# A change to a kernel

A Trainium2 kernel in raw Bass. Each change is traced through the code before it is run; then its result is given, and at the end why.

## The inputs

From the reference program:

~~~python
D_MODEL = 1024
BATCH = 1
SEQ = 1024
DEPTH = 2
DEC_BATCH = 8
DEC_SEQ = 16
PAST_LEN = 512
CHUNK = 64
N_ATTN_LAYERS = (DEPTH + 1) // 2
N_SSM_LAYERS = DEPTH // 2
EPS = 1e-6
F32 = jnp.float32
A_HEADS = 8
A_KV_HEADS = 2
A_GROUP = A_HEADS // A_KV_HEADS
HEAD_DIM = 64
A_WIDTH = A_HEADS * HEAD_DIM
KV_WIDTH = A_KV_HEADS * HEAD_DIM
WINDOW = 128
BAND_CHUNKS = WINDOW // CHUNK
ROPE_DIM = HEAD_DIM // 4
ROPE_THETA = 500000.0
ATTN_SCALE = HEAD_DIM ** -0.5
WIN_CACHE = min(WINDOW, PAST_LEN)
WIN_PROMPT = min(WINDOW, SEQ)
B_WIDTH = D_MODEL // 2
B_CONV = 3
AB_IN = A_WIDTH + 2 * KV_WIDTH + 3 * B_WIDTH
AB_OUT_IN = A_WIDTH + B_WIDTH
SSM_INNER = 2 * D_MODEL
SSM_HEADDIM = 64
SSM_HEADS = SSM_INNER // SSM_HEADDIM
SSM_GROUPS = 4
SSM_HPG = SSM_HEADS // SSM_GROUPS
SSM_STATE = 128
SSM_CONV = 4
SSM_GN = SSM_GROUPS * SSM_STATE
SSM_CONV_CH = SSM_INNER + 2 * SSM_GN
SSM_IN = 2 * SSM_INNER + 2 * SSM_GN + SSM_HEADS
D_FF = -(-8 * D_MODEL // (3 * 256)) * 256
def setup_inputs(seed: int = 0) -> dict:
    key = jax.random.key(seed)
    ks = jax.random.split(key, 26)
    NA, NS = N_ATTN_LAYERS, N_SSM_LAYERS
    def nrm(k, shape, scale):
        return jax.random.normal(k, shape, F32) * scale
    dt0 = jnp.exp(jax.random.uniform(ks[20], (NS, SSM_HEADS), F32, math.log(1e-3), math.log(1e-1)))
    return {
        'x_prompt': nrm(ks[0], (BATCH, SEQ, D_MODEL), 1.0),
        'x_sample': nrm(ks[1], (DEC_BATCH, DEC_SEQ, D_MODEL), 1.0),
        'cache_attn_k': nrm(ks[2], (NA, DEC_BATCH, WIN_CACHE, A_KV_HEADS, HEAD_DIM), 1.0),
        'cache_attn_v': nrm(ks[3], (NA, DEC_BATCH, WIN_CACHE, A_KV_HEADS, HEAD_DIM), 1.0),
        'state_sconv': nrm(ks[4], (NA, DEC_BATCH, B_CONV - 1, B_WIDTH), 1.0),
        'state_ssm_conv': nrm(ks[5], (NS, DEC_BATCH, SSM_CONV - 1, SSM_CONV_CH), 1.0),
        'state_ssm': nrm(ks[6], (NS, DEC_BATCH, SSM_HEADS, SSM_HEADDIM, SSM_STATE), 0.1),
        'norm_g': 1.0 + nrm(ks[7], (DEPTH, 4, D_MODEL), 0.05),
        'ab_w_in': nrm(ks[8], (NA, D_MODEL, AB_IN), D_MODEL ** -0.5),
        'ab_w_out': nrm(ks[9], (NA, AB_OUT_IN, D_MODEL), AB_OUT_IN ** -0.5),
        'attn_sinks': nrm(ks[10], (NA, A_HEADS), 0.5),
        'sconv_w': nrm(ks[11], (NA, B_CONV, B_WIDTH), B_CONV ** -0.5),
        'ssm_w_in': nrm(ks[12], (NS, D_MODEL, SSM_IN), D_MODEL ** -0.5),
        'ssm_conv_w': nrm(ks[13], (NS, SSM_CONV, SSM_CONV_CH), SSM_CONV ** -0.5),
        'ssm_conv_b': nrm(ks[14], (NS, SSM_CONV_CH), 0.02),
        'ssm_dt_bias': dt0 + jnp.log(-jnp.expm1(-dt0)),
        'ssm_a_log': jnp.log(jax.random.uniform(ks[15], (NS, SSM_HEADS), F32, 1.0, 16.0)),
        'ssm_d': 1.0 + nrm(ks[16], (NS, SSM_HEADS), 0.1),
        'ssm_norm_g': 1.0 + nrm(ks[17], (NS, SSM_INNER), 0.05),
        'ssm_w_out': nrm(ks[18], (NS, SSM_INNER, D_MODEL), SSM_INNER ** -0.5),
        'ffn_w_gate': nrm(ks[19], (DEPTH, D_MODEL, D_FF), D_MODEL ** -0.5),
        'ffn_w_up': nrm(ks[21], (DEPTH, D_MODEL, D_FF), D_MODEL ** -0.5),
        'ffn_w_down': nrm(ks[22], (DEPTH, D_FF, D_MODEL), D_FF ** -0.5),
    }
def setup_inputs(seed=0):
    import zlib
    import numpy as np
    out = dict(_drawn_inputs(seed))
    spreads = {}
    factors = {'attn_sinks': 8.0}
    for name, (base, spread) in spreads.items():
        noise = np.random.default_rng([zlib.crc32(name.encode()), seed]).standard_normal(out[name].shape)
        drawn = base * np.exp(spread * noise) if base else spread * noise
        out[name] = __import__('jax').numpy.asarray(drawn.astype(out[name].dtype))
    for name, factor in factors.items():
        out[name] = (out[name] * factor).astype(out[name].dtype)
    return out
~~~

## The kernel

This version passes the check below. Parts that the changes do not touch are left out, as marked.

~~~python
from contextlib import ExitStack
import numpy as np
import concourse.bass as bass
from concourse import mybir
F32, F16 = mybir.dt.float32, mybir.dt.float16
AF = mybir.ActivationFunctionType
ALU = mybir.AluOpType
AX_X = mybir.AxisListType.X
ds = bass.ds
P = 128
D, SEQ, STREAMS, STEP = 1024, 1024, 8, 16
T = SEQ + STREAMS * STEP
TT = T // P
BLOCKS, BW = 3, T // 3
BT = TT // BLOCKS
KD = D // P
HEADS, GROUP, HD, CHUNK = 8, 4, 64, 64
PAST = 512
ROPE = HD // 4
DFF = 2816
FT = DFF // P
DOWN_K = FT // 2
SG, SHPG, SHD, SN = 4, 8, 64, 128
SHEADS = SG * SHPG
GW = SHPG * SHD
UNIT = KD * P
WSCALE = 64.0
# ... lines 28 to 33 left out
class Core:
    def __init__(self, nc, ctx, segments):
        self.nc, self.ctx = nc, ctx
# ... lines 37 to 39 left out
        for w, _ in segments:
# ... lines 41 to 48 left out
        self.x_stored = self.sem("x_stored")
        self.x_stores = 0
        self.kv_stored = self.sem("kv_stored")
        self.stage_sems = []
    def sbuf(self, name, shape, dtype, ctx=None):
        return (ctx or self.ctx).enter_context(self.nc.sbuf_tensor(name, shape, dtype))
    def psum(self, name, shape, ctx):
        return ctx.enter_context(self.nc.psum_tensor(name, shape, F32))
    def sem(self, name):
        self.stage_sems.append(self.nc.alloc_semaphore(name))
        return self.stage_sems[-1]
# ... lines 60 to 66 left out
    def load_weights(self, sp, u, i=0):
# ... lines 68 to 76 left out
    def split_hi(self, act, u, i=0, acc=None, acc_value=None):
# ... lines 78 to 83 left out
        self.nc.scalar.activation(self.w_hi[:, u % 2, 0:cols], self.w_raw[:, u % 2, 0:cols], AF.Copy,
                                  scale=WSCALE).then_inc(self.w_hi_ready, 1)
    def split_lo(self, dve, u, i=0, acc=None, acc_value=None):
# ... lines 87 to 95 left out
    def weights_split(self, pe, u, i=0):
        pe.wait_ge(self.w_hi_ready, u + 1 + 2 * i)
        pe.wait_ge(self.w_lo_ready, u + 1 + 2 * i)
    def multiply(self, out, u, k_tiles, x_hi, x_lo, k0, cols, first, last, tile_ready=None):
        for k in range(k_tiles):
            if tile_ready is not None:
                tile_ready(k)
            wh = self.w_hi[:, u % 2, k * P:(k + 1) * P]
            wl = self.w_lo[:, u % 2, k * P:(k + 1) * P]
            xh, xl = x_hi[:, k0 + k, cols], x_lo[:, k0 + k, cols]
            self.nc.tensor.matmul(out, wh, xh, start=(first and k == 0), stop=False)
            self.nc.tensor.matmul(out, wh, xl, start=False, stop=False)
            mm = self.nc.tensor.matmul(out, wl, xh, start=False, stop=(last and k == k_tiles - 1))
        return mm
def blk(b):
    return slice(b * BW, (b + 1) * BW)
def run(engine, n, body):
    body(0, True, n == 1)
    if n > 3:
        with engine.Fori(1, n - 1) as i:
            body(i, False, False)
    else:
        for i in range(1, n - 1):
            body(i, False, False)
    if n > 1:
        body(n - 1, False, True)
# ... lines 122 to 129 left out
def split_u(c, eng, split, s, u, i, last, acc, per=BLOCKS):
# ... lines 131 to 135 left out
class Rms:
    def __init__(self, c, ctx, tag, banks, blocks):
        self.c, self.banks = c, banks
        self.nth = {b: n + 1 for n, b in enumerate(blocks)}
        self.sum_ready, self.root_ready, self.inv_ready, self.spread_ready = (
            c.sem(f"{tag}_{x}") for x in ("sum_ready", "root_ready", "inv_ready", "spread_ready"))
        self.root = c.sbuf(tag + "_root", [P, len(blocks), BT], F32, ctx)
        self.inv = c.sbuf(tag + "_inv", [P, len(blocks), BT], F32, ctx)
    def sums(self, pe, b):
        for k, t in enumerate(tiles_of(b)):
            mm = pe.matmul(self.banks[b][:, BW + k:BW + k + 1], self.c.acc[:, t * P:(t + 1) * P],
                           self.c.ones[:, 0:1], start=True, stop=True)
        mm.then_inc(self.sum_ready, 1)
    def roots(self, act, b):
        act.wait_ge(self.sum_ready, self.nth[b])
        self.c.nc.scalar.activation(self.root[:, self.nth[b] - 1, :], self.banks[b][:, BW:BW + BT], AF.Sqrt,
                                    bias=self.c.eps[:, 0:1], scale=MODEL_SCALE).then_inc(self.root_ready, 1)
    def inverses(self, dve, b):
        dve.wait_ge(self.root_ready, self.nth[b])
        n = self.nth[b] - 1
        self.c.nc.vector.reciprocal(self.inv[:, n, :], self.root[:, n, :]).then_inc(self.inv_ready, 1)
    def spread(self, pe, b):
        pe.wait_ge(self.inv_ready, self.nth[b])
        for k in range(BT):
            mm = pe.matmul(self.banks[b][:, k * P:(k + 1) * P],
                           self.inv[:, self.nth[b] - 1, k:k + 1].to_broadcast([P, P]), self.c.ident,
                           start=True, stop=True)
        mm.then_inc(self.spread_ready, 1)
def tiles_of(b):
    return range(BT * b, BT * (b + 1))
class Lead:
    def __init__(self, c, ctx, tag, post, pre, x_in, x_out, banks, bufs, pool_lo=5, early=False, tail=False):
        self.c, self.post, self.pre, self.x_in, self.x_out, self.pool_lo = c, post, pre, x_in, x_out, pool_lo
        self.early, self.tail = early, tail
        blocks = list(range(BLOCKS))
        self.res = [] if not post else RES_EARLY if tail else blocks[len(RES_EARLY):] if early else blocks
        self.squares = SQ_EARLY if tail else [] if not pre else blocks[len(SQ_EARLY):] if early else blocks
        self.pool_x = not pre
        self.xr, self.sq, self.h = bufs
        self.slots = self.xr.shape[1] if post else 0
        self.ring = self.sq.shape[1]
        self.x_loaded = [[c.sem(f"{tag}_x_loaded{b}{k}") for k in range(2)] for b in range(BLOCKS)]
# ... lines 178 to 187 left out
    def x_done(self, engine, tiles):
        if self.pool_x:
            engine.wait_ge(self.x_ready, (tiles + 1) // 2)
            if tiles > 1:
                engine.wait_ge(self.x_pool, tiles // 2)
        else:
            engine.wait_ge(self.x_ready, tiles)
    def load_x(self, sp, n):
        b, half = self.res[n], KD // 2
# ... lines 197 to 201 left out
    def store_x(self, sp, n):
        half = KD // 2
# ... lines 204 to 208 left out
    def sync(self, sp, between=None):
        if not self.post:
            half = KD // 2
            for b in range(BLOCKS):
                for k in range(2):
                    rows = slice(k * half, (k + 1) * half)
                    sp.dma_start(self.c.y[:, rows, blk(b)], self.x_in[:, rows, blk(b)]
                                 ).then_inc(self.x_loaded[b][k], 16)
                between(b)
            return
        for n in range(len(self.res)):
            self.load_x(sp, n)
        for n in range(len(self.res)):
            self.store_x(sp, n)
    def sync_end(self, sp):
        if self.post:
            sp.wait_ge(self.c.x_stored, 16 * self.c.x_stores)
    def tensor(self, pe, work=None):
# ... lines 227 to 257 left out
    def sums(self, pe, b):
        if b in self.squares:
            pe.wait_ge(self.sum_done, (KD - 1) * (self.squares.index(b) + 1))
        self.rms_x.sums(pe, b)
    def tile_ready(self, pe, b):
        def wait(k):
            if k < self.pool_lo:
                pe.wait_ge(self.lo_pool, self.pool_lo * b + k + 1)
            else:
                pe.wait_ge(self.lo_dve, (KD - self.pool_lo) * b + k - self.pool_lo + 1)
        return wait
# ... lines 269 to 282 left out
    def residual(self, dve, b, tiles):
# ... lines 284 to 286 left out
        def scale(j):
            y = c.y[:, j, blk(b)]
            v.scalar_tensor_tensor(y, y, c.gain(*self.post, j), self.rms_y.banks[b][:, 0:BW],
                                   ALU.mult, ALU.mult).then_inc(self.scaled, 1)
# ... lines 291 to 303 left out
    def vector(self, dve, between=None):
# ... lines 305 to 314 left out
        def finish(b):
# ... lines 316 to 325 left out
            for j in range(self.pool_lo, KD):
                dve.wait_ge(self.hi_ready, KD * b + j + 1)
# ... lines 328 to 338 left out
    def square(self, act, b, tiles):
# ... lines 340 to 342 left out
        for j in tiles:
            if self.post and b in self.res:
                self.x_done(act, KD * self.res.index(b) + j + 1)
            elif not self.post:
                act.wait_ge(self.x_loaded[b][2 * j // KD], 16)
            n = (KD - 1) * self.squares.index(b) + j - 1
            if j and n >= self.ring:
                act.wait_ge(self.sum_done, n - self.ring + 1)
            out = self.sq[:, n % self.ring] if j else c.acc[:, blk(b)]
            self.c.nc.scalar.activation(out, c.y[:, j, blk(b)], AF.Square).then_inc(self.sq_ready, 1)
    def scalar(self, act, between=None):
        a, c = self.c.nc.scalar, self.c
        def root(b):
            self.rms_x.roots(act, b)
        def finish(b):
            for j in range(KD):
                act.wait_ge(self.h_ready, KD * b + j + 1)
                a.copy(c.x_hi[:, j, blk(b)], self.h[:, j]).then_inc(self.hi_ready, 1)
        if self.early and self.pre:
            root(0)
        for b in self.res:
            self.rms_y.roots(act, b)
        if self.pre:
            self.in_turn(lambda b, tiles: self.square(act, b, tiles), root, finish, between)
    def add_x_pool(self, pool, b):
        n, c = self.res.index(b), self.c
        for j in range(1, KD, 2):
            pool.wait_ge(self.x_loaded[b][2 * j // KD], 16)
            pool.wait_ge(self.scaled, KD * n + j + 1)
            y = c.y[:, j, blk(b)]
            c.nc.gpsimd.tensor_tensor(y, y, self.xr[:, n % self.slots, j], ALU.add).then_inc(self.x_pool, 1)
    def add_squares(self, pool, b, tiles):
        for j in tiles if b in self.squares else ():
            if j:
                i = self.squares.index(b)
                n = (KD - 1) * i + j - 1
                pool.wait_ge(self.sq_ready, KD * i + j + 1)
                if n:
                    pool.wait_ge(self.sum_done, n)
                acc = self.c.acc[:, blk(b)]
                self.c.nc.gpsimd.tensor_tensor(acc, acc, self.sq[:, n % self.ring], ALU.add).then_inc(self.sum_done, 1)
    def gpsimd(self, pool):
        g, c = self.c.nc.gpsimd, self.c
        def finish(b):
            for j in range(self.pool_lo):
                pool.wait_ge(self.hi_ready, KD * b + j + 1)
                g.tensor_tensor(c.x_lo[:, j, blk(b)], self.h[:, j], c.x_hi[:, j, blk(b)], ALU.subtract
                                ).then_inc(self.lo_pool, 1)
        if self.pre:
            self.in_turn(lambda b, tiles: self.add_squares(pool, b, tiles), lambda b: None, finish)
# ... lines 393 to 398 stand in the diff
    return xr, c.sbuf(tag + "_sq", [P, ring, BW], F32, ctx), c.sbuf(tag + "_h", [P, KD, BW], F32, ctx) if h else None
def stage_qkv(c, a, s):
    nc, n, rot = c.nc, 6, 5
    with ExitStack() as ctx:
        tables = c.sbuf("rope_tables", [P, 2, T], F32, ctx)
        raw = c.sbuf("qkv_raw", [P, 3, BW], F32, ctx)
        part = c.sbuf("rope_parts", [P, 2, 2, BW], F32, ctx)
        bank = [c.psum(f"qkv{b}", [P, 512], ctx) for b in range(3)]
        swapped = [c.psum(f"swapped{b}", [P, 512], ctx) for b in range(3)]
        lead = Lead(c, ctx, "n0_lead", None, (0, 0), a["x"], None, swapped,
                    lead_buffers(c, ctx, "n0", 0), pool_lo=2)
        tables_loaded = c.sem("tables_loaded")
        consts_loaded, eps_set = c.sem("consts_loaded"), c.sem("eps_set")
        acc_ready, raw_ready, swap_ready, v_ready = (c.sem(x) for x in
                                                     ("qkv_acc", "qkv_raw_ready", "qkv_swapped", "v_ready"))
        cos_done, sin_done, rope_done = c.sem("rope_cos"), c.sem("rope_sin"), c.sem("rope_done")
        block = ctx.enter_context(nc.Block())
        def q_parts(j, b):
            lo, hi = b * BW // CHUNK, min((b + 1) * BW, SEQ) // CHUNK
            parts = [(c.q_prompt[:, lo:hi, j, :], 0, (hi - lo) * CHUNK)]
            if b == BLOCKS - 1:
                parts.append((c.q_stream[:, :, j, :], (hi - lo) * CHUNK, BW))
            return parts
        @block.sync
        def _(sp):
# ... lines 424 to 430 left out
            lead.sync(sp, constants_and_weights)
# ... lines 432 to 442 left out
        def _(pe):
# ... lines 444 to 449 left out
            def first_unit(b, part, hook):
                if part == 0:
                    c.multiply(bank[b][:, 0:BW], s, KD, c.x_hi, c.x_lo, 0, blk(b), True, True, hook
                               ).then_inc(acc_ready, 1)
# ... lines 454 to 458 left out
            for j in range(1, n):
                c.weights_split(pe, s + j)
                for b in range(BLOCKS):
                    m = 3 * j + b
                    pe.wait_ge(raw_ready, m - 2)
                    c.multiply(bank[b][:, 0:BW], s + j, KD, c.x_hi, c.x_lo, 0, blk(b), True, True
                               ).then_inc(acc_ready, 1)
# ... lines 466 to 468 left out
        def _(act):
# ... lines 470 to 484 left out
        def _(dve):
# ... lines 486 to 511 left out
        def _(pool):
# ... lines 513 to 522 left out
def stage_mixer(c, a, s):
    nc = c.nc
    scale = HD ** -0.5
# ... lines 526 to 528 left out
    with ExitStack() as ctx:
# ... lines 530 to 545 left out
        v_ready, v_copied, o_ready, out_ready, hi_ready, lo_ready = (
# ... lines 547 to 549 left out
        gate = c.sbuf("gate_c", [P, T], F32, ctx)
# ... lines 551 to 553 left out
        bank = [c.psum(f"cv{b}", [P, 512], ctx) for b in range(2)]
        hist_loaded, zeroed, taps_loaded = c.sem("shist_loaded"), c.sem("shist_zeroed"), c.sem("staps_loaded")
        acc_ready, gate_ready, u_ready, tap_done, gated_ready, gated_hi, gated_lo = (
# ... lines 557 to 565 left out
        def shape(step):
# ... lines 567 to 577 left out
        def _(sp):
# ... lines 579 to 597 left out
        def _(pe):
            def front(i):
# ... lines 600 to 606 left out
                for g in range(2):
                    half = slice(64 * g, 64 * g + 64)
# ... lines 609 to 642 left out
            def times_values(i):
# ... lines 644 to 650 left out
                for g in range(2):
                    half = slice(64 * g, 64 * g + 64)
# ... lines 653 to 682 left out
        def _(dve):
# ... lines 684 to 758 left out
            def products_read(ms):
                for m in ms:
                    j, kind, b = products[m]
                    src = bank[m % 2]
                    lo, hi = b * BW, min((b + 1) * BW, SEQ)
# ... lines 764 to 800 left out
        def _(act):
# ... lines 802 to 852 left out
        def _(pool):
# ... lines 854 to 870 left out
def stage_project_y(c, tag, s, per, k_tiles, x_hi, x_lo, post, x_in, x_out):
    nc = c.nc
    steps = KD * per // 2
    tiles = 2 // per
    end = s + KD * per
    with ExitStack() as ctx:
        sq = c.sbuf(tag + "_sq", [P, 3, BW], F32, ctx)
        bank = [c.psum(f"{tag}{b}", [P, 512], ctx) for b in range(3)]
        last_bank = bank if per == 2 else [c.psum(f"{tag}_last{b}", [P, 512], ctx) for b in range(3)]
        early = Lead(c, ctx, tag + "_tail", post, None, x_in, x_out,
                     [c.psum(f"{tag}_tail{b}", [P, 512], ctx) for b in RES_EARLY],
                     lead_buffers(c, ctx, tag + "_tail", 1, 2, False), tail=True)
        acc_ready, y_ready, sq_ready, sum_done = (c.sem(f"{tag}_{x}") for x in ("acc", "y", "sq", "sum"))
        block = ctx.enter_context(nc.Block())
        @block.sync
        def _(sp):
# ... lines 887 to 894 left out
        def _(pe):
# ... lines 896 to 912 left out
            def body(i, first, last):
# ... lines 914 to 928 left out
        def _(act):
# ... lines 930 to 946 left out
            def body(i, first, last):
# ... lines 948 to 950 left out
                for j in range(2):
                    if per == 1 or j == 1:
                        t = j if per == 1 else 0
                        for b in range(BLOCKS):
                            m = 3 * t + b
                            act.wait_ge(acc_ready, 3 * j + b + 1 + 6 * i)
                            nc.scalar.mul(c.y[:, ds(tiles * i + t, 1), blk(b)], bank[b][:, 0:BW].unsqueeze(1),
                                          1 / WSCALE).then_inc(y_ready, 1)
                            if not (first and m < 3):
                                act.wait_ge(sum_done, m - 2 + 3 * tiles * i)
                            nc.scalar.activation(sq[:, b, :], bank[b][:, 0:BW], AF.Square, scale=1 / WSCALE
                                                 ).then_inc(sq_ready, 1)
# ... lines 963 to 965 left out
        def _(dve):
            def last_step(i):
                def add(b):
                    for t in range(tiles):
                        n = 3 * tiles * i + tiles * b + t
                        dve.wait_ge(sq_ready, n + 1)
                        dve.wait_ge(sum_done, n)
                        nc.vector.tensor_tensor(c.acc[:, blk(b)], c.acc[:, blk(b)], sq[:, n % 3, :], ALU.add
                                                ).then_inc(sum_done, 1)
                add(0)
                early.rms_y.inverses(dve, 0)
                dve.wait_ge(y_ready, 3 * tiles * i + tiles)
# ... lines 978 to 985 left out
            def body(i, first, last):
# ... lines 987 to 989 left out
                for j in range(2):
                    if per == 1 or j == 1:
                        t = j if per == 1 else 0
                        for b in range(BLOCKS):
                            m = 3 * t + b
                            dve.wait_ge(sq_ready, m + 1 + 3 * tiles * i)
                            if first and t == 0:
                                nc.vector.tensor_copy(c.acc[:, blk(b)], sq[:, b, :]).then_inc(sum_done, 1)
                            else:
                                dve.wait_ge(sum_done, m - 2 + 3 * tiles * i)
                                nc.vector.tensor_tensor(c.acc[:, blk(b)], c.acc[:, blk(b)], sq[:, b, :], ALU.add
                                                        ).then_inc(sum_done, 1)
                    split_u(c, dve, c.split_lo, s, s + j, i, False, acc_ready)
            run(dve, steps, body)
        @block.gpsimd
        def _(pool):
            early.add_x_pool(pool, 0)
            early.add_squares(pool, 0, range(KD))
            early.add_x_pool(pool, 1)
def stage_final(c, a, x_in):
    with ExitStack() as ctx:
        banks = [c.psum(f"end_spread{b}", [P, 512], ctx) for b in range(BLOCKS)]
        lead = Lead(c, ctx, "end", (1, 3), None, x_in, a["y_out"], banks, lead_buffers(c, ctx, "end", 1), early=True)
        block = ctx.enter_context(c.nc.Block())
        @block.sync
        def _(sp):
            lead.sync(sp)
            lead.sync_end(sp)
        @block.tensor
        def _(pe):
            lead.tensor(pe)
        @block.scalar
        def _(act):
            lead.scalar(act)
        @block.vector
        def _(dve):
            lead.vector(dve)
        @block.gpsimd
        def _(pool):
            lead.gpsimd(pool)
# ... lines 1030 to 1054 stand in the diff
            load_ring(c, sp, s, s + 2 * FT)
# ... lines 1056 to 1114 stand in the diff
        mid_lo = c.sbuf(tag + "_mid_lo", [P, FT, T], F16, ctx)
        stage_gate_up(c, tag + "_gu", s, mid_hi, mid_lo, (layer, 1), (layer, 2), x_in, x_mid, early)
        c.end_stage()
        stage_project_y(c, tag + "_dn", s + 2 * FT, 2, DOWN_K, mid_hi, mid_lo, (layer, 3), x_mid, x_out)
        c.end_stage()
class SSM:
    def __init__(self, c, ctx):
        shape = [P, TT, SHEADS]
        self.dt, self.ea, self.dend = (c.sbuf("ssm_" + n, shape, F32, ctx) for n in ("dt", "ea", "dend"))
        self.chunk_decay = c.sbuf("ssm_chunk_decay", [P, SEQ // P, SHEADS], F32, ctx)
        self.stream_decay = c.sbuf("ssm_stream_decay", [P, STREAMS, SHEADS], F32, ctx)
        self.d = c.sbuf("ssm_d", [P, SHEADS], F32, ctx)
        self.da_hi, self.da_lo = (c.sbuf("ssm_" + n, shape, F16, ctx) for n in ("da_hi", "da_lo"))
        self.tri_strict = c.sbuf("ssm_tri_strict", [P, P], F16, ctx)
class Dt:
    def __init__(self, c, s, m, banks, mem, work):
        self.c, self.s, self.m = c, s, m
        self.rows_loaded, self.acc_ready, self.sums_ready = c.sem("ssm_rows_loaded"), c.sem("dt_acc"), c.sem("dt_sums")
        self.neg_abs, self.exp_done, self.u_ready, self.ln_done, self.da_ready, self.a_ready = (
            c.sem("dt_" + x) for x in ("neg_abs", "exp", "u", "ln", "da", "a"))
        self.da_split, self.step, self.diff_ready, self.decays = (
            c.sem("dt_" + x) for x in ("da_split", "step", "diff", "decays"))
        self.ps_dt, self.ps_cum, self.ps_tot, self.ps_str = banks
        self.work = work[:, 0:6 * TT * SHEADS].rearrange("p (k n) -> p k n", k=6)
        ends = np.cumsum([0, TT * SHEADS, STREAMS * SHEADS, SHEADS, 3 * SHEADS]).tolist()
        dta, by_s, self.neg_a, rows = (mem[:, lo:hi] for lo, hi in zip(ends, ends[1:]))
        self.dta = dta.rearrange("p (t h) -> p t h", t=TT)
        self.by_s = by_s.rearrange("p (t h) -> p t h", t=STREAMS)
        self.rows = rows.rearrange("p (k h) -> p k h", k=3)
    def flat(self, t):
        return t[:, :, :].rearrange("p a b -> p (a b)")
    def w(self, k):
        return self.work[:, k, :]
    def project(self, pe, b, ready):
# ... lines 1149 to 1151 left out
        for t in tiles_of(b):
# ... lines 1153 to 1159 left out
            if t == TT - 1:
                mm.then_inc(self.acc_ready, 1)
    def sums(self, pe):
        c, n, np_ = self.c, TT * SHEADS, SEQ // P * SHEADS
        pe.wait_ge(self.da_ready, 2)
        da = self.flat(self.dta)
        pe.matmul(self.ps_cum[:, 0:np_], c.tri_incl, da[:, 0:np_], start=True, stop=True)
        pe.matmul(self.ps_cum[:, np_:n], c.tri_block, da[:, np_:n], start=True, stop=True)
        pe.matmul(self.ps_tot[:, 0:np_], c.ones, da[:, 0:np_], start=True, stop=True)
        pe.matmul(self.ps_tot[:, np_:n], c.block_ones, da[:, np_:n], start=True, stop=True)
        pe.matmul(self.ps_str[:, 0:STREAMS * SHEADS], c.ones, self.flat(self.by_s), start=True, stop=True
                  ).then_inc(self.sums_ready, 1)
    def vector_start(self, dve):
        v, c, n = self.c.nc.vector, self.c, TT * SHEADS
        dve.wait_ge(self.rows_loaded, 16)
        dve.wait_ge(self.acc_ready, 1)
        bias = self.rows[:, 0, :].unsqueeze(1).to_broadcast([P, TT, SHEADS])
        v.scalar_tensor_tensor(self.w(0).rearrange("p (a b) -> p a b", a=TT),
                               self.ps_dt[:, 0:n].rearrange("p (a b) -> p a b", a=TT), 1 / WSCALE, bias,
                               ALU.mult, ALU.add).then_inc(self.step, 1)
        dve.wait_ge(self.step, 1)
        v.tensor_scalar(self.w(1), self.w(0), -1.0, None, ALU.mult).then_inc(self.step, 1)
# ... lines 1182 to 1185 left out
        v.tensor_scalar(self.w(3), self.w(2), 1.0, None, ALU.add).then_inc(self.u_ready, 1)
# ... lines 1187 to 1236 left out
def stage_ssm(c, a, s, m, x_in, x_out):
# ... lines 1238 to 1240 left out
    with ExitStack() as ctx:
# ... lines 1242 to 1257 left out
        sq = flat[:, 0:3 * BW].rearrange("p (b n) -> p b n", b=3)
        SLOTS = 4
# ... lines 1260 to 1266 left out
        early = g_parts[:, :, :, :].rearrange("p a j t -> p (a j t)").bitcast(F32)
        lead = Lead(c, ctx, "dt_lead", (0, 3), (1, 0), x_in, x_out, conv_bank,
# ... lines 1269 to 1274 left out
        sem = lambda name: c.sem("ss_" + name)
# ... lines 1276 to 1295 left out
        def wait_ge(engine, semaphore, value):
            if not isinstance(value, int) or value > 0:
                engine.wait_ge(semaphore, value)
        def each_group(engine, body, end=None):
# ... lines 1300 to 1322 left out
        ring = [(k + 1) % SLOTS for k in range(STREAMS)]
# ... lines 1324 to 1335 left out
        def _(sp):
# ... lines 1337 to 1386 left out
        def _(pe):
# ... lines 1388 to 1559 left out
            def split(g, j, z=None):
                u = turn_base(g) + j
                wait_ge(act, c.w_loaded[u % 2], 16 * (u // 2 + 1) + 16 * (n_units // 2) * g)
                if z is not None:
                    wait_ge(act, z_ready, TT * g)
                    q = 2 * z
                    out = wz_hi[:, q:q + 2, :].rearrange("p a b -> p (a b)")
                else:
                    out = c.w_hi[:, u % 2, 0:UNIT]
                nc.scalar.activation(out, c.w_raw[:, u % 2, 0:UNIT], AF.Copy, scale=WSCALE
                                     ).then_inc(c.w_hi_ready, 1)
# ... lines 1571 to 1589 left out
            def silu(g, j):
                wait_ge(act, tap_done, 8 * (j + 1) + 8 * n_conv * g)
                nc.scalar.activation(xbc[:, j, :], xbc[:, j, :], AF.Silu, bias=bias[:, ds(n_conv * g + j, 1)]
                                     ).then_inc(xbc_ready, 1)
# ... lines 1594 to 1695 left out
            def split(g, j, z=None):
                u = turn_base(g) + j
                wait_ge(dve, c.w_hi_ready, u + 1 + n_units * g)
                if z is not None:
                    q = 2 * z
                    hi, lo = (w[:, q:q + 2, :].rearrange("p a b -> p (a b)") for w in (wz_hi, wz_lo))
                    wait_ge(dve, z_ready, TT * g)
                else:
                    hi, lo = c.w_hi[:, u % 2, 0:UNIT], c.w_lo[:, u % 2, 0:UNIT]
                v_.scalar_tensor_tensor(lo, c.w_raw[:, u % 2, 0:UNIT], WSCALE, hi, ALU.mult, ALU.subtract
                                        ).then_inc(c.w_lo_ready, 1)
# ... lines 1707 to 1799 left out
            def add_square(n):
                b = n % 3
                dve.wait_ge(ysq_ready, n + 1)
                if n < 3:
                    ins = v_.tensor_copy(c.acc[:, blk(b)], sq[:, b, :])
                else:
                    dve.wait_ge(ysum_done, n - 2)
                    ins = v_.tensor_tensor(c.acc[:, blk(b)], c.acc[:, blk(b)], sq[:, b, :], ALU.add)
                ins.then_inc(ysum_done, 1)
# ... lines 1809 to 1975 left out
        c.x_hi, c.x_lo = c.sbuf("x_hi", [P, KD, T], F16), c.sbuf("x_lo", [P, KD, T], F16)
        c.y = c.sbuf("y", [P, KD, T], F32)
        c.acc = c.sbuf("acc", [P, T], F32)
# ... lines 1979 to 1984 left out
        c.gain = lambda layer, which, j: c.gains[:, (layer * 4 + which) * KD + j:(layer * 4 + which) * KD + j + 1]
# ... lines 1986 to 2026 left out
    half = ROPE // 2
# ... lines 2028 to 2043 left out
    lead = w.shape[:-1]
# ... lines 2045 to 2091 left out
    rows = np.stack([i["ssm_dt_bias"][0], i["ssm_a_log"][0], i["ssm_d"][0]])
# ... lines 2093 to 2111 left out
    sp = r["new_state_prompt"].T.reshape(1, 1, SHEADS, SHD, SN)
# ... lines 2113 to 2127 left out
~~~

## The check

Each version is built for the chip and then run in the instruction-level simulator with its race detector on. The run must end, and the outputs must be finite and agree with the reference within bounds. A version can fail by a data race, a semaphore race, a deadlock, NaN or inf, wrong values, a read of memory that it has not written, or a refusal by the build. The simulator fills memory that was never written with NaN and refuses most reads of bytes that still belong to an earlier tile.

## Change 1, to the kernel above

~~~diff
--- before.py
+++ after.py
@@ -393,6 +393,189 @@
             return
         for b in self.res:
             self.add_x_pool(pool, b)
+class Start:
+    def __init__(self, c, ctx, tag, post, pre, x_in, x_out, y_banks, x_banks, bufs, early, pool_tiles):
+        self.c, self.post, self.pre, self.x_in, self.x_out = c, post, pre, x_in, x_out
+        self.early, self.pool_tiles = early, pool_tiles
+        self.res = [2] if early else list(range(BLOCKS))
+        self.squares = [1, 2] if early else list(range(BLOCKS))
+        self.xr, self.sq = bufs
+        self.slots, self.ring = self.xr.shape[1], self.sq.shape[1]
+        self.x_loaded = [[c.sem(f"{tag}_x_loaded{b}{k}") for k in range(2)] for b in range(BLOCKS)]
+        self.rms_y = Rms(c, ctx, tag + "_post", y_banks, self.res)
+        self.rms_x = Rms(c, ctx, tag + "_pre", x_banks, range(BLOCKS))
+        self.scaled, self.x_ready, self.x_pool = (
+            c.sem(f"{tag}_{x}") for x in ("scaled", "x_ready", "x_pool"))
+        self.sq_ready, self.sum_done, self.hi_ready, self.lo_ready, self.factor_ready = (
+            c.sem(f"{tag}_{x}") for x in ("sq", "sum", "hi", "lo", "factor"))
+    def x_done(self, engine, b, tiles):
+        if b not in self.res:
+            return
+        n = self.res.index(b)
+        on_pool = sum(j in self.pool_tiles for j in range(tiles))
+        if tiles > on_pool:
+            engine.wait_ge(self.x_ready, (KD - len(self.pool_tiles)) * n + tiles - on_pool)
+        if on_pool:
+            engine.wait_ge(self.x_pool, len(self.pool_tiles) * n + on_pool)
+    def sync(self, sp):
+        half = KD // 2
+        for n, b in enumerate(self.res):
+            for k in range(2):
+                if n >= self.slots:
+                    self.x_done(sp, self.res[n - self.slots], half * (k + 1))
+                rows = slice(k * half, (k + 1) * half)
+                sp.dma_start(self.xr[:, n % self.slots, rows], self.x_in[:, rows, blk(b)]).then_inc(self.x_loaded[b][k], 16)
+        for b in self.res:
+            for k in range(2):
+                self.x_done(sp, b, half * (k + 1))
+                rows = slice(k * half, (k + 1) * half)
+                sp.dma_start(self.x_out[:, rows, blk(b)], self.c.y[:, rows, blk(b)]).then_inc(self.c.x_stored, 16)
+                self.c.x_stores += 1
+    def sync_end(self, sp):
+        sp.wait_ge(self.c.x_stored, 16 * self.c.x_stores)
+    def sums(self, pe, b):
+        if b in self.squares:
+            pe.wait_ge(self.sum_done, (KD - 1) * (self.squares.index(b) + 1))
+        if b > 1:
+            pe.wait_ge(self.factor_ready, b - 1)
+        self.rms_x.sums(pe, b)
+    def tile_ready(self, pe, b):
+        def wait(k):
+            pe.wait_ge(self.lo_ready, KD * b + k + 1)
+        return wait
+    def tensor(self, pe, work):
+        if self.early:
+            self.rms_y.sums(pe, 2)
+            self.sums(pe, 0)
+            self.rms_y.spread(pe, 2)
+            self.rms_x.spread(pe, 0)
+        else:
+            for b in self.res:
+                self.rms_y.sums(pe, b)
+            self.rms_y.spread(pe, 0)
+        for b in range(BLOCKS):
+            work(b, 0, self.tile_ready(pe, b))
+            if not self.early and b + 1 < BLOCKS:
+                self.rms_y.spread(pe, b + 1)
+            work(b, 1, None)
+            if b + 1 < BLOCKS:
+                n = b + 1 if self.early else b
+                self.sums(pe, n)
+                if b or not self.early:
+                    self.rms_x.spread(pe, n)
+    def tensor_last(self, pe, part):
+        if part == 0:
+            self.sums(pe, 2)
+        else:
+            self.rms_x.spread(pe, 2)
+    def residual(self, dve, b, j):
+        v, c, n = self.c.nc.vector, self.c, self.res.index(b)
+        if j < KD:
+            y = c.y[:, j, blk(b)]
+            v.scalar_tensor_tensor(y, y, c.gain(*self.post, j), self.rms_y.banks[b][:, 0:BW], ALU.mult, ALU.mult
+                                   ).then_inc(self.scaled, 1)
+        if j and j - 1 not in self.pool_tiles:
+            y = c.y[:, j - 1, blk(b)]
+            dve.wait_ge(self.x_loaded[b][2 * (j - 1) // KD], 16)
+            dve.wait_ge(self.scaled, KD * n + j)
+            v.tensor_tensor(y, y, self.xr[:, n % self.slots, j - 1], ALU.add).then_inc(self.x_ready, 1)
+    def part_lo(self, dve, b, j):
+        c = self.c
+        dve.wait_ge(self.hi_ready, KD * b + j + 1)
+        if b in self.res and j in self.pool_tiles:
+            self.x_done(dve, b, j + 1)
+        c.nc.vector.scalar_tensor_tensor(c.x_lo[:, j, blk(b)], c.y[:, j, blk(b)], c.gain(*self.pre, j),
+                                         c.x_hi[:, j, blk(b)], ALU.mult, ALU.subtract).then_inc(self.lo_ready, 1)
+    def factor(self, dve, b):
+        c = self.c
+        dve.wait_ge(self.rms_x.spread_ready, b + 1)
+        c.nc.vector.tensor_scalar(c.acc[:, blk(b)], self.rms_x.banks[b][:, 0:BW], 1 / WSCALE, None, ALU.mult
+                                  ).then_inc(self.factor_ready, 1)
+    def vector(self, dve):
+        if self.early:
+            for j in range(4):
+                self.part_lo(dve, 0, j)
+            self.rms_y.inverses(dve, 2)
+            self.rms_x.inverses(dve, 0)
+            for j in range(4, KD):
+                self.part_lo(dve, 0, j)
+            self.factor(dve, 0)
+            for j in range(KD):
+                self.part_lo(dve, 1, j)
+            self.block_in(dve, 2)
+            self.rms_x.inverses(dve, 1)
+            self.factor(dve, 1)
+            return
+        for b in self.res:
+            self.rms_y.inverses(dve, b)
+        for b in self.res:
+            self.block_in(dve, b)
+            if b:
+                self.rms_x.inverses(dve, b - 1)
+                self.factor(dve, b - 1)
+    def block_in(self, dve, b):
+        dve.wait_ge(self.rms_y.spread_ready, self.rms_y.nth[b])
+        for j in range(KD + 3):
+            if j <= KD:
+                self.residual(dve, b, j)
+            if j >= 3:
+                self.part_lo(dve, b, j - 3)
+    def vector_last(self, dve):
+        self.rms_x.inverses(dve, 2)
+        self.factor(dve, 2)
+    def part_hi(self, act, b, j):
+        c = self.c
+        self.x_done(act, b, j + 1)
+        c.nc.scalar.activation(c.x_hi[:, j, blk(b)], c.y[:, j, blk(b)], AF.Copy, scale=c.gain(*self.pre, j)
+                               ).then_inc(self.hi_ready, 1)
+    def square(self, act, b, j):
+        c = self.c
+        n = (KD - 1) * self.squares.index(b) + j - 1
+        if j and n >= self.ring:
+            act.wait_ge(self.sum_done, n - self.ring + 1)
+        out = self.sq[:, n % self.ring] if j else c.acc[:, blk(b)]
+        c.nc.scalar.activation(out, c.y[:, j, blk(b)], AF.Square).then_inc(self.sq_ready, 1)
+    def scalar(self, act):
+        if self.early:
+            for j in range(4):
+                self.part_hi(act, 0, j)
+            self.rms_y.roots(act, 2)
+            self.rms_x.roots(act, 0)
+            for j in range(4, KD):
+                self.part_hi(act, 0, j)
+        else:
+            for b in self.res:
+                self.rms_y.roots(act, b)
+        for b in self.squares:
+            for j in range(KD):
+                self.part_hi(act, b, j)
+                if b == 2 and j == 4:
+                    self.rms_x.roots(act, 1)
+                if not self.early and b == 1 and j == 4:
+                    self.rms_x.roots(act, 0)
+                self.square(act, b, j)
+    def scalar_last(self, act):
+        self.rms_x.roots(act, 2)
+    def add_square(self, pool, b, j):
+        i = self.squares.index(b)
+        n = (KD - 1) * i + j - 1
+        pool.wait_ge(self.sq_ready, KD * i + j + 1)
+        if n:
+            pool.wait_ge(self.sum_done, n)
+        acc = self.c.acc[:, blk(b)]
+        self.c.nc.gpsimd.tensor_tensor(acc, acc, self.sq[:, n % self.ring], ALU.add).then_inc(self.sum_done, 1)
+    def gpsimd(self, pool):
+        c = self.c
+        for b in self.squares:
+            for j in range(KD):
+                if b in self.res and j in self.pool_tiles:
+                    n = self.res.index(b)
+                    y = c.y[:, j, blk(b)]
+                    pool.wait_ge(self.x_loaded[b][2 * j // KD], 16)
+                    pool.wait_ge(self.scaled, KD * n + j + 1)
+                    c.nc.gpsimd.tensor_tensor(y, y, self.xr[:, n % self.slots, j], ALU.add).then_inc(self.x_pool, 1)
+                if j:
+                    self.add_square(pool, b, j)
 RES_EARLY, SQ_EARLY = [0, 1], [0]
 def lead_buffers(c, ctx, tag, slots=2, ring=4, h=True):
     xr = c.sbuf(tag + "_xr", [P, slots, KD, BW], F32, ctx) if slots else None
@@ -1030,25 +1213,31 @@
 def stage_gate_up(c, tag, s, mid_hi, mid_lo, post, pre, x_in, x_out, early):
     nc = c.nc
     with ExitStack() as ctx:
-        sil = c.sbuf(tag + "_silu", [P, 3, BW], F32, ctx)
+        gate = c.sbuf(tag + "_gate", [P, 3, BW], F32, ctx)
         mid = c.sbuf(tag + "_mid", [P, 3, BW], F32, ctx)
-        bank = [c.psum(f"{tag}{b}", [P, 512], ctx) for b in range(6)]
+        bank = [c.psum(f"{tag}{b}", [P, 512], ctx) for b in range(8)]
         late_hi, late_lo = (x[:, FT - 18:FT, :].rearrange("p j t -> p (j t)").bitcast(F32) for x in (mid_hi, mid_lo))
         xr = late_hi[:, 0:2 * KD * BW].rearrange("p (a j t) -> p a j t", a=2, j=KD)
         sq = late_lo[:, 0:4 * BW].rearrange("p (k t) -> p k t", k=4)
-        h = late_lo[:, 4 * BW:(4 + KD) * BW].rearrange("p (j t) -> p j t", j=KD)
-        lead = Lead(c, ctx, tag + "_lead", post, pre, x_in, x_out, bank[3:6], (xr, sq, h), 4 if early else 5,
-                    early)
-        acc_ready, sil_ready, mid_ready, hi_ready, lo_ready = (
-            c.sem(f"{tag}_{x}") for x in ("acc", "sil", "mid", "hi", "lo"))
+        lead = Start(c, ctx, tag + "_lead", post, pre, x_in, x_out, bank[3:6], [bank[6], bank[7], bank[6]], (xr, sq), early,
+                     (1, 3, 5) if early else (3, 6))
+        acc_ready, scaled, sil_ready, gate_ready, mid_ready, hi_ready, lo_ready = (
+            c.sem(f"{tag}_{x}") for x in ("acc", "scaled", "sil", "gate", "mid", "hi", "lo"))
         block = ctx.enter_context(nc.Block())
-        def acc_at(first, j, b):
-            return 2 * b + j + 1 if first else 3 * j + b + 1
-        def split_next(eng, split, j, i, first, last):
-            if first:
-                split(eng, s + j + 2, 0, acc_ready, 5 + j)
+        LEADING = 2
+        def acc_at(i, leading, j, b):
+            return (2 * b + j if leading else 3 * j + b) + 1 + 6 * i
+        def split_next(eng, split, j, i, leading, last):
+            if leading:
+                split(eng, s + 2 * i + j + 2, 0, acc_ready, 6 * i + 5 + j)
             else:
                 split_u(c, eng, split, s, s + j, i, last, acc_ready)
+        def each_step(engine, body):
+            for i in range(LEADING):
+                body(i, True, False)
+            with engine.Fori(LEADING, FT - 1) as i:
+                body(i, False, False)
+            body(FT - 1, False, True)
         @block.sync
         def _(sp):
             lead.sync(sp)
@@ -1056,59 +1245,107 @@
             lead.sync_end(sp)
         @block.tensor
         def _(pe):
+            def product(i, j, b, hook=None):
+                if not (isinstance(i, int) and i == 0):
+                    pe.wait_ge((scaled, mid_ready)[j], b - 2 + 3 * i)
+                c.multiply(bank[3 * j + b][:, 0:BW], s + j, KD, c.x_hi, c.x_lo, 0, blk(b), True, True, hook
+                           ).then_inc(acc_ready, 1)
             def first_step(b, j, hook):
                 c.weights_split(pe, s + j)
-                c.multiply(bank[3 * j + b][:, 0:BW], s + j, KD, c.x_hi, c.x_lo, 0, blk(b), True, True, hook
-                           ).then_inc(acc_ready, 1)
-            def body(i, first, last):
-                if first:
+                product(0, j, b, hook)
+            def body(i, leading, last):
+                if leading and i == 0:
                     lead.tensor(pe, first_step)
-                    return
-                for j, used in enumerate((sil_ready, mid_ready)):
-                    c.weights_split(pe, s + j, i)
+                elif leading:
                     for b in range(BLOCKS):
-                        pe.wait_ge(used, b - 2 + 3 * i)
-                        c.multiply(bank[3 * j + b][:, 0:BW], s + j, KD, c.x_hi, c.x_lo, 0, blk(b), True, True
-                                   ).then_inc(acc_ready, 1)
-            run(pe, FT, body)
+                        for j in range(2):
+                            c.weights_split(pe, s + j, i)
+                            product(i, j, b)
+                            if b == 0 and j == 1:
+                                lead.tensor_last(pe, 0)
+                            if b == 1 and j == 0:
+                                lead.tensor_last(pe, 1)
+                else:
+                    for j in range(2):
+                        c.weights_split(pe, s + j, i)
+                        for b in range(BLOCKS):
+                            product(i, j, b)
+            each_step(pe, body)
         @block.scalar
         def _(act):
             lead.scalar(act)
-            def body(i, first, last):
+            def silu(i, b):
+                act.wait_ge(scaled, b + 1 + 3 * i)
+                nc.scalar.activation(gate[:, b, :], gate[:, b, :], AF.Silu).then_inc(sil_ready, 1)
+            def high(i, b):
+                act.wait_ge(mid_ready, b + 1 + 3 * i)
+                nc.scalar.copy(mid_hi[:, ds(i, 1), blk(b)], mid[:, b, :].unsqueeze(1)).then_inc(hi_ready, 1)
+            def body(i, leading, last):
+                if leading and i == 0:
+                    silu(0, 0)
+                    silu(0, 1)
+                    for j in range(2):
+                        high(0, j)
+                        split_next(act, c.split_hi, j, 0, True, False)
+                    lead.scalar_last(act)
+                    silu(0, 2)
+                    high(0, 2)
+                    return
                 for b in range(BLOCKS):
-                    act.wait_ge(acc_ready, acc_at(first, 0, b) + 6 * i)
-                    if not first:
-                        act.wait_ge(mid_ready, b - 2 + 3 * i)
-                    nc.scalar.activation(sil[:, b, :], bank[b][:, 0:BW], AF.Silu, scale=1 / WSCALE
-                                         ).then_inc(sil_ready, 1)
-                split_next(act, c.split_hi, 0, i, first, last)
+                    silu(i, b)
+                split_next(act, c.split_hi, 0, i, leading, last)
                 for b in range(BLOCKS):
-                    act.wait_ge(mid_ready, b + 1 + 3 * i)
-                    nc.scalar.copy(mid_hi[:, ds(i, 1), blk(b)], mid[:, b, :].unsqueeze(1)).then_inc(hi_ready, 1)
-                split_next(act, c.split_hi, 1, i, first, last)
-            run(act, FT, body)
+                    high(i, b)
+                split_next(act, c.split_hi, 1, i, leading, last)
+            each_step(act, body)
         @block.vector
         def _(dve):
             lead.vector(dve)
-            def body(i, first, last):
-                split_next(dve, c.split_lo, 0, i, first, last)
+            def scale(i, leading, b):
+                dve.wait_ge(acc_ready, acc_at(i, leading, 0, b))
+                if leading:
+                    dve.wait_ge(lead.factor_ready, b + 1)
+                if not (isinstance(i, int) and i == 0):
+                    dve.wait_ge(mid_ready, b - 2 + 3 * i)
+                nc.vector.tensor_tensor(gate[:, b, :], bank[b][:, 0:BW], c.acc[:, blk(b)], ALU.mult).then_inc(scaled, 1)
+            def combine(i, leading, b):
+                dve.wait_ge(acc_ready, acc_at(i, leading, 1, b))
+                dve.wait_ge(gate_ready, b + 1 + 3 * i)
+                if not (isinstance(i, int) and i == 0):
+                    dve.wait_ge(lo_ready, b - 2 + 3 * i)
+                nc.vector.tensor_tensor(mid[:, b, :], bank[3 + b][:, 0:BW], gate[:, b, :], ALU.mult).then_inc(mid_ready, 1)
+            def body(i, leading, last):
+                if leading and i == 0:
+                    scale(0, True, 0)
+                    scale(0, True, 1)
+                    for j in range(2):
+                        combine(0, True, j)
+                        split_next(dve, c.split_lo, j, 0, True, False)
+                    lead.vector_last(dve)
+                    scale(0, True, 2)
+                    combine(0, True, 2)
+                    return
                 for b in range(BLOCKS):
-                    dve.wait_ge(acc_ready, acc_at(first, 1, b) + 6 * i)
-                    dve.wait_ge(sil_ready, b + 1 + 3 * i)
-                    if not first:
-                        dve.wait_ge(lo_ready, b - 2 + 3 * i)
-                    nc.vector.scalar_tensor_tensor(mid[:, b, :], bank[3 + b][:, 0:BW], 1 / WSCALE, sil[:, b, :],
-                                                   ALU.mult, ALU.mult).then_inc(mid_ready, 1)
-                split_next(dve, c.split_lo, 1, i, first, last)
-            run(dve, FT, body)
+                    scale(i, leading, b)
+                split_next(dve, c.split_lo, 0, i, leading, last)
+                for b in range(BLOCKS):
+                    combine(i, leading, b)
+                split_next(dve, c.split_lo, 1, i, leading, last)
+            each_step(dve, body)
         @block.gpsimd
         def _(pool):
             lead.gpsimd(pool)
-            with pool.Fori(0, FT) as i:
+            def body(i):
+                for b in range(BLOCKS):
+                    pool.wait_ge(sil_ready, b + 1 + 3 * i)
+                    nc.gpsimd.tensor_tensor(gate[:, b, :], gate[:, b, :], c.acc[:, blk(b)], ALU.mult
+                                            ).then_inc(gate_ready, 1)
                 for b in range(BLOCKS):
                     pool.wait_ge(hi_ready, b + 1 + 3 * i)
                     nc.gpsimd.tensor_tensor(mid_lo[:, ds(i, 1), blk(b)], mid[:, b, :].unsqueeze(1),
                                             mid_hi[:, ds(i, 1), blk(b)], ALU.subtract).then_inc(lo_ready, 1)
+            with pool.Fori(0, FT) as i:
+                body(i)
 def feed_forward(c, tag, s, layer, x_in, x_mid, x_out, early):
     with ExitStack() as ctx:
         mid_hi = c.sbuf(tag + "_mid_hi", [P, FT, T], F16, ctx)
~~~

### Trace

1. The diff, hunk by hunk.
   - Hunk 1 adds class `Start`. It touches `c.y`, `c.x_hi`, `c.x_lo`, `c.acc`, `xr`, `sq`, two `Rms` objects, and the semaphores `x_loaded`, `scaled`, `x_ready`, `x_pool`, `sq`, `sum`, `hi`, `lo`, `factor` and `c.x_stored`.
   - Hunk 2, top: `sil` becomes `gate` (same shape), the PSUM list grows from 6 to 8, the view `h` goes, and `lead` becomes a `Start` with x banks 6, 7, 6. `LEADING = 2`, `acc_at` and `split_next` are rewritten, and `each_step` is new.
   - Hunk 3, PE: step 1 runs block by block with `tensor_last` interleaved; banks 0 to 7.
   - Hunk 3, ACT, DVE, Pool: scale, silu in place, multiplication by `c.acc` on Pool, combine; semaphores `scaled`, `sil_ready`, `gate_ready`, `mid_ready`, `hi_ready`, `lo_ready`.

2. PSUM space. Eight tiles of `[P, 512]` F32 are eight banks of 2 KiB, which is the 16 KiB that the Trainium skill (PSUM page) gives each partition. `stage_project_y` with `per == 1` also opens 3 + 3 + 2 = 8 banks, so nothing persistent sits there. This closes.

3. SBUF views. `late_hi` starts at row 4 of `mid_hi`. `xr` takes 2·8·384 = 6144 fp32, which is 12288 fp16 or 10.7 rows, so rows 4 to 14. `sq` takes 1536 fp32, rows 4 to 6 of `mid_lo`. Those rows are first overwritten as middle activations at i = 4, long after the residual. No overlap in time.

4. Algebra. `part_hi` and `part_lo` store y·gain without the norm. `factor` sets `acc = inv / WSCALE`. `scale` gives gate = bank·acc, silu runs on it, Pool multiplies by acc, and combine multiplies by the up bank. That equals silu(gate)·up with both normalised and unscaled. The algebra holds. Engines are legal too: Pool touches only SBUF (`gate`, `acc`, `mid`), and each DVE instruction has at most one PSUM tensor.

5. Is bank 6 shared safely by blocks 0 and 2? `sums(2)` waits `factor_ready` >= 1, which comes after DVE's read of bank 6 for block 0. `spread(0)` waits `inv_ready`, which follows the ACT read of columns 384 to 386. Closed.

6. Non-early PE order in `Start.tensor`. Post sums for 0, 1, 2, then `rms_y.spread(0)`. With b = 0: work, `rms_y.spread(1)`, work, n = 0, `sums(0)`, `rms_x.spread(0)`. With b = 1: n = 1, `sums(1)`, `rms_x.spread(1)`. With b = 2 there is no sum. `tensor_last` then does `sums(2)` and `rms_x.spread(2)`. DVE does `inverses(b - 1)` and `factor(b - 1)` after `block_in(1)` and `block_in(2)`, then `vector_last` for block 2. The indices 0, 1, 2 match on both engines, and `block_in(1)` waits for `rms_y.spread(1)`, already issued. This branch closes.

7. Early PE order, with `res = [2]`, `squares = [1, 2]`. Before the loop: `rms_y.sums(2)`, `sums(0)`, `rms_y.spread(2)`, `rms_x.spread(0)`. `spread_ready` of `rms_x` becomes 1. The question is which block each later call takes.
   - b = 0: `n = b + 1 if self.early else b` gives 1. `sums(1)` waits `sum_done` >= 7 and raises `sum_ready` to 2. The guard `if b or not self.early` is false, so no spread follows.
   - b = 1: n = 2. `sums(2)` waits `sum_done` >= 14 and `factor_ready` >= 1, and raises `sum_ready` to 3. The guard is true, so `self.rms_x.spread(pe, n)` is `spread(2)`, not `spread(1)`.
   - `spread(2)` runs `pe.wait_ge(self.inv_ready, self.nth[b])` with `nth[2]` = 3.

8. Can `inv_ready` reach 3? Each `inverses` adds 1. Early `vector` calls `rms_x.inverses(dve, 0)`, then after `block_in(2)` `rms_x.inverses(dve, 1)`, so the count reaches 2. The next DVE instruction is `factor(1)`: `dve.wait_ge(self.rms_x.spread_ready, b + 1)`, which needs 2. The third inverse is only in `vector_last`, in body step 0, after `lead.vector(dve)` returns.
   `spread_ready` is 1 from `spread(0)`; its next increment is the last matmul of the `spread(2)` on which PE is stopped. So PE waits for `inv_ready` 3, which DVE issues only after passing `spread_ready` 2, which PE issues only after passing that wait. No `spread(1)` exists anywhere in the early branch: `tensor_last` also asks for 2.

9. Does everything up to that point run, so that the cycle is really met? ACT does `part_hi(0, ·)`, the roots for y block 2 and x block 0, then blocks 1 and 2. Its `rms_x.roots(act, 1)` at b = 2, j = 4 needs `sum_ready` 2, given at PE's b = 0 trip.
   That trip needs `lo_ready` 8 and `sum_done` 7, both from block 0 and 1 work. Pool's adds at tiles 1, 3, 5 of block 2 wait `scaled` 2, 4, 6, raised by DVE's residual running three tiles ahead of `part_lo`. `hi(2, 1)` needs `x_pool` 1, given before Pool's own `add_square(2, 1)`. `sum_done` reaches 14.
   PE's work on blocks 0 and 1 needs units s and s + 1 already split, as the old first step did. So PE arrives at `spread(2)` and DVE at `factor(1)`. ACT afterwards stops at `silu(0, 0)`, waiting `scaled` from DVE's body, so it cannot help.

10. Is the early branch run? The callers of `feed_forward` are left out. `stage_project_y` always builds a tail `Lead` that adds the residual of `RES_EARLY` blocks 0 and 1 and squares block 0, so the feed-forward after it must use `early`, with `res = [2]`; otherwise those blocks would get their residual twice. The `per == 1` form of that stage is separate from the feed-forward's own down projection, which passes 2, so it precedes a feed-forward. The branch `(1, 3, 5) if early` points the same way.

11. Remaining places, briefly. `acc_at` for leading steps is 2b + j + 1 + 6i and PE's block-major order gives that count; `split_next` waits 6i + 5 + j, the last use of the unit. `gate` goes DVE, ACT, Pool, DVE, and its next writer waits `mid_ready` >= b + 1 + 3(i - 1). `mid` reuse waits `lo_ready`. In step 0, the pieces for blocks 0 and 1 need neither block 2's root nor its factor, so that interleaving would run. `split_u` is left out, but its call is unchanged.

12. Weighing. One certain fault stands: in the early branch PE spreads block 2 where DVE needs block 1's spread, with semaphore counts 2 and 1 that can never advance. It is independent of timing. No race or bad operand was found ahead of it. The forecast is a deadlock in the first early feed-forward, with PE at `inv_ready` >= 3 and DVE at `spread_ready` >= 2.

Verdict before the run: it deadlocks (chance of passing: 4 in 100).

### Result

The version deadlocked.

~~~text
DeadlockException: Deadlock detected!
simulate(): machine quiescent with 22 timeline(s) still parked — deadlock:
  Core 0: DVE waits for PE, PE waits for DVE.
  The program has branches, so an instruction said to be still to come may never run.
  Core 0: DVE is stuck at I-6098 (TensorScalarPtr, kernel.py:492): f0_gu_lead_pre_spread_ready (Sem119) is 1 and must be >= 2. PE I-5260 (Matmult, kernel.py:160) would add 1, but comes 2 instructions after I-5258, where PE is stuck; 1 more instruction wo
~~~

## Trying a fix

Steps 7 and 8 name it: DVE I-6098 is `factor(1)`, with `spread_ready` at 1 and needing 2; PE is stuck at I-5258. The message is cut before PE's semaphore. PE must issue `spread(1)` on trip 1 and leave `sums(2)` to `tensor_last`, or block 2 is summed twice.

~~~diff
--- before.py
+++ after.py
@@ -460,8 +460,10 @@
             work(b, 1, None)
             if b + 1 < BLOCKS:
-                n = b + 1 if self.early else b
-                self.sums(pe, n)
+                if not self.early:
+                    self.sums(pe, b)
+                elif b == 0:
+                    self.sums(pe, 1)
                 if b or not self.early:
-                    self.rms_x.spread(pe, n)
+                    self.rms_x.spread(pe, b)
     def tensor_last(self, pe, part):
         if part == 0:
~~~

Early PE now spreads block 1 at `inv_ready` 2, so `factor(1)` passes at 2; `tensor_last` gives the third sum and spread, matching `roots(2)`, `inverses(2)` and `factor(2)`. The other branch keeps its order. PSUM use is unchanged, and bank 6 is still guarded by `factor_ready` 1. What remains is a fault later in the feed-forward that the deadlock hid, likely around the weight ring in the left-out lines, or in the numbers. Passing is clearly the likelier outcome. Chance of passing: 85 in 100.

The patched version passed the check.

The pass confirms that the early order now runs to its end with outputs within bounds; it was not run on a chip. The patch cures the fault and adds no wait. It gives up the sums of block 2 inside the loop, which `tensor_last` already repeats; that those had to go too was not tested alone. The non-early order is unchanged, and no other printed place needs the same mend. The forecast's doubt about the weight ring was a guess at left-out lines.

## Why change 1 failed

The rule comes from the code's counts: `Rms` waits for `self.nth[b]` and each call adds one, so each block needs one sum, root, inverse and spread, in the same block order on all engines. Before the change this stage used `Lead`, whose `tensor` is left out, so what kept its order cannot be read here. A chip would also hang (not run): the Trainium skill's page on hangs lists an unsatisfiable set of semaphore waits as a cause.

The trace in hindsight. The forecast was right, and steps 7 and 8 decided it. Step 9's path to the stop agrees with the message. Step 10 rested on left-out callers of `feed_forward`; the stop at a count of 2 confirms that the early order ran, since the non-early order issues `spread(1)`. Step 11's claim that the interleaved first steps would run is borne out for the simulator by the patched version.

To carry over. When one loop serves two schedules through a shifted index, list the block that each call takes on every engine in each schedule, and check that every semaphore count one engine waits for has its matching call on the other, and that the other engine can reach that call without first passing a wait that depends on the first engine's going on.
